# A change to a kernel

A Trainium2 kernel in raw Bass. Each change is traced through the code before it is run; then its result is given, and at the end why.

## The inputs

From the reference program:

~~~python
D_MODEL = 1024
BATCH = 1
SEQ = 256
DEPTH = 1
POOL_WIDTH = D_MODEL // 2
POOL_WINDOWS = (2, 4, 8, 16)
POOL_GROUPS = len(POOL_WINDOWS)
POOL_GC = POOL_WIDTH // POOL_GROUPS
HEAD_DIM = 64
ATTN_HEADS = (D_MODEL // 2) // HEAD_DIM
ATTN_WIDTH = ATTN_HEADS * HEAD_DIM
MOBA_BLOCK = 256
MOBA_TOPK = 3
QUERY_CHUNK = 64
ROPE_THETA = 500000.0
ROT_DIM = HEAD_DIM // 4
N_BRANCH = 2
IN_WIDTH = 2 * POOL_WIDTH + 4 * ATTN_WIDTH + N_BRANCH * D_MODEL
EPS = 1e-6
D_MIX = D_MODEL
RET_HEADS = 4
RET_DK = 128
RET_DV = 128
RET_CHUNK = 128
NSA_HEADS = 8
NSA_KV_GROUPS = 2
NSA_HPG = NSA_HEADS // NSA_KV_GROUPS
NSA_DH = 64
CMP_LEN = 32
CMP_STRIDE = 16
CMP_HID = 256
SEL_BLOCK = 64
SEL_TOPN = 16
WINDOW = 512
Q_BLOCK = 128
FORCED_SCORE = 1e9
ROPE_THETA_2 = 10000.0
PEER_HEADS = 8
PEER_NKEYS = 128
PEER_EXPERTS = PEER_NKEYS * PEER_NKEYS
PEER_TOPK = 16
PEER_DQ = 256
PEER_DHALF = PEER_DQ // 2
PEER_TOK_BLOCK = 128
NORM_EPS = 1e-6
KV_COLS = NSA_KV_GROUPS * NSA_DH
def setup_inputs(seed=0):
    out = dict(first_inputs(seed))
    for name, value in second_inputs(seed + 1).items():
        if name != "x":
            out[name + "_2"] = value
    return out
def setup_inputs(seed=0):
    import zlib
    import numpy as np
    out = dict(_drawn_inputs(seed))
    spreads = {}
    factors = {'b_ada': 8.0,
     'g_norm': 5.375,
     'pool_scale': 4.367,
     'b_ada_2': 3.038,
     'g_norm_mix_2': 7.641,
     'pe_cmp_k_2': 8.0,
     'pe_cmp_v_2': 7.079,
     'w_cmp_k1_2': 3.254,
     'b_cmp_k1_2': 8.0,
     'w_cmp_k2_2': 3.15,
     'b_cmp_v1_2': 40.959,
     'g_norm_ffn_2': 6.717,
     'g_norm_final_2': 7.839}
    for name, (base, spread) in spreads.items():
        noise = np.random.default_rng([zlib.crc32(name.encode()), seed]).standard_normal(out[name].shape)
        drawn = base * np.exp(spread * noise) if base else spread * noise
        out[name] = __import__('jax').numpy.asarray(drawn.astype(out[name].dtype))
    for name, factor in factors.items():
        out[name] = (out[name] * factor).astype(out[name].dtype)
    return out
~~~

## The kernel

This version passes the check below. Parts that the changes do not touch are left out, as marked.

~~~python
from contextlib import ExitStack
import numpy as np
import concourse.bass as bass
from concourse import mybir
F32 = mybir.dt.float32
F32R = mybir.dt.float32r
U32 = mybir.dt.uint32
ALU = mybir.AluOpType
ACT = mybir.ActivationFunctionType
AX = mybir.AxisListType.X
P = 128
T = 256
NT = T // P
D = 1024
# ... lines 15 to 17 left out
PANEL = C * 512
SLOTS = 4
H = 8
NEG = -1e30
LOWEST = -3e38
NCMP = 15
K16 = 16
# ... lines 25 to 37 stand in the diff
STREAM += [("ada1", 2, PANEL, "dve"), ("ada1", 3, PANEL, "dve"), ("ada1", 0, PANEL, "row"), ("ada1", 1, PANEL, "dve")]
STREAM += [("in1", 2, PANEL, "pe"), ("in1", 3, PANEL, "pe")]
# ... lines 40 to 50 left out
AT = {(name, i): n for n, (name, i, _, _) in enumerate(STREAM)}
ADA = [n for n, s in enumerate(STREAM) if s[3] == "dve"]
ROWS = [n for n, s in enumerate(STREAM) if s[3] == "row"]
START = 3
BLOCK_ONE = sum(n < AT["out1", 0] for n in ADA)
# ... lines 56 to 70 left out
    def high(name, i, halves=(0, 1)):
# ... lines 72 to 79 left out
    def heads(first, count, later, small={}, lag=1):
# ... lines 81 to 146 left out
    gate = ADA[-2:]
    piece = lambda k, first, last: [("sum", gate[k], c) for c in range(first, last)]
    both = lambda i: [("proj", "in2", i, t) for t in range(NT)]
# ... lines 150 to 230 left out
for k, (n, half) in enumerate(UNITS):
# ... lines 232 to 239 left out
def tables():
    f = np.float32
    tok = np.arange(T, dtype=f)
    def rope(theta, rot):
        inv = f(theta) ** (-np.arange(0, rot, 2, dtype=f) / f(rot))
        ang = (tok[:, None] * inv[None, :]).astype(f)
        both = np.stack([np.cos(ang), np.sin(ang)], 1).astype(f)
# ... lines 247 to 258 left out
    ok = (np.arange(NCMP)[None, None, :] * 16 + 31 <= (np.arange(NT)[None, :, None] * P + p[:, None, None]))
    bmask = (p[:, None] // 16 == np.arange(8)[None, :])
    sel = ((p[:, None] == np.arange(P)[None, :] % 16) & (p[:, None] < NCMP))
# ... lines 262 to 268 stand in the diff
        for t in range(T):
            lo = max(t + 1 - w, 0)
# ... lines 271 to 275 left out
    for xs in (parts, keep):
        at = 0
# ... lines 278 to 281 left out
def program(nc, d, out):
    offsets = d["offsets"]
    with ExitStack() as ctx:
# ... lines 285 to 288 left out
        sem = lambda name: ctx.enter_context(nc.semaphore(name))
        G = sb("G", P * T)
# ... lines 291 to 294 left out
        gateA, gfin, gateB = (rows[:, k * D:(k + 1) * D] for k in range(3))
        n_tab, n_keep = d["tab"].shape[1], d["keep"].shape[1]
        tab = sb("tab", n_tab + 1024)
        keep = sb("keep", n_keep)
        small = sb("small", 744)
        TMP = SLOTS * PANEL
        HALF = PANEL // 2
        over = lambda name, first, off, cols: nc.alloc_sbuf_tensor_at(name, [P, cols], F32R, offset=address[first] + 4 * off)
        gs_r = over("gs_r", "x", 0, 4 * T)
# ... lines 304 to 311 left out
        def view(tensor, off, *dims):
            n = int(np.prod(dims))
            v = tensor[:, off:off + n]
            if len(dims) == 1:
                return v
            names = "abcd"[:len(dims)]
            sizes = {names[k]: dims[k] for k in range(1, len(dims))}
# ... lines 319 to 325 stand in the diff
        ident, ones = table("ident"), table("ones")
        rope1 = table("rope1", 2, NT, 8)
        ropeR = table("ropeR", 2, NT, 64)
# ... lines 329 to 352 left out
        pbuf = [rtm(384 * k, 384) for k in range(2)] + [rows[:, 0:384]]
# ... lines 354 to 391 left out
        sq = col(4)
# ... lines 393 to 400 left out
        eq = tmp(11776, H, K16, K16)
        tv = tmp(13824, H, K16)
        tju = tmp(13952, H, K16)
# ... lines 404 to 409 stand in the diff
        w_low = [view(x, 512 * k, BATCH, P) for k in range(2)]
# ... lines 411 to 423 stand in the diff
        ps = ps[0:2] + [pair[1 + b // 2][:, (b % 2) * 512:(b % 2) * 512 + 512] for b in range(4)] + ps[2:4]
        wpair = [view(pair[1 + b], 0, BATCH, 2, P) for b in range(2)]
# ... lines 426 to 438 left out
        var_ready, rstd_ready, xn_ready = sem("var_ready"), sem("rstd_ready"), sem("xn_ready")
# ... lines 440 to 449 left out
        ret_p, ret_done, gn_var, gn_rstd = sem("ret_p"), sem("ret_done"), sem("gn_var"), sem("gn_rstd")
        sel_ready = sem("sel_ready")
# ... lines 452 to 458 stand in the diff
        up_high_ready, m_high_ready = sem("up_high_ready"), sem("m_high_ready")
        x1_high_ready, x1_low_ready = sem("x1_high_ready"), sem("x1_low_ready")
        h_high_ready, h_low_ready = sem("h_high_ready"), sem("h_low_ready")
        col_done, gelu_done = sem("col_done"), sem("gelu_done")
# ... lines 463 to 465 left out
        w_done, w_copied, z_done = sem("w_done"), sem("w_copied"), sem("z_done")
        gs_high, gs_low = sem("gs_high"), sem("gs_low")
        gate_in, gate_step, gate_full = sem("gate_in"), sem("gate_step"), sem("gate_full")
# ... lines 469 to 475 stand in the diff
            if before:
                eng.wait_ge(freed[b], before)
# ... lines 478 to 480 left out
        def bank_read(eng, s):
            b, n, _, _ = USE[s]
            eng.wait_ge(full[b], n)
# ... lines 484 to 486 left out
        def evacuated(eng, s):
            eng.wait_ge(freed[USE[s][0]], USE[s][3])
        def wait_panel(eng, n, halves=(0, 1)):
# ... lines 490 to 492 left out
        def panel_used(eng, n):
            if STREAM[n][3] == "dve":
                eng.wait_ge(acc_ready, ADA.index(n) + 1)
            elif STREAM[n][3] == "row":
                eng.wait_ge(row_full, ROWS.index(n) + 1)
            else:
                b, count, _, _ = USE[LAST_USE[n]]
                eng.wait_ge(full[b], count)
        def chained(eng, semaphore):
# ... lines 502 to 506 left out
            def link(ins):
                eng.wait_ge(semaphore, mark(ins))
            return link, mark
        i16p = ps[6][:, 0:16 * K16].rearrange("p (g k) -> p g k", g=16)
        rank_p = ps[6][:, 384:512].bitcast(U32).rearrange("p (h k) -> p h k", h=H)
# ... lines 512 to 518 stand in the diff
            at = (n % SLOTS) * PANEL
            if STREAM[n][0] in ("poolup", "attnup"):
                cols = slice(half * 512, (half + 1) * 512)
# ... lines 522 to 528 left out
        def unit_done(eng, k):
            if isinstance(UNIT_END[k], int):
                eng.wait_ge(split_part, UNIT_END[k])
# ... lines 532 to 534 left out
        def wait_low(eng, k):
            if k in POOL_UNITS:
                eng.wait_ge(split_low, 4 * (POOL_UNITS.index(k) + 1))
            else:
                eng.wait_ge(split_low_dve, DVE_UNITS.index(k) + 1)
        turned = [s for s in STEPS if s[0] == "mT"]
        def turned_high(eng, s):
            eng.wait_ge(m_high_ready, turned.index(s) + 1)
        def wq_half(h):
            n = AT[("wq", h // 2)]
            part = slice((h % 2) * HALF, (h % 2 + 1) * HALF)
            at = (n % SLOTS) * PANEL + (h % 2) * HALF
            high = view(wq_high_r, ((h + 1) % 3) * HALF, HALF)
            return n, slot[n % SLOTS][:, part], high, view(wq_low_r, at, HALF)
        def with_weights(j):
# ... lines 550 to 555 stand in the diff
        @block.sync
        def _(sp):
            sp.dma_start(c1, d["c1"]).then_inc(first_in, 16)
            loads = [(keep[:, :], d["keep"]), (c2, d["c2"]), (b1c, d["b1"]), (b2c, d["b2"]),
                     (gcol, d["g"]), (pe, d["pe"]), (cb1, d["cb1"])]
            for n, (name, i, cols, user) in enumerate(STREAM):
# ... lines 562 to 564 left out
                for half in range(2):
                    part = slice(half * (cols // 2), (half + 1) * (cols // 2))
                    sp.dma_start(slot[n % SLOTS][:, part], src[:, part]).then_inc(panel_in[n % SLOTS][half], 16)
                if n == 0:
                    sp.dma_start(xv, d["x"]).then_inc(x_in, 16)
                    for dst, src in loads:
                        sp.dma_start(dst, src).then_inc(consts_in, 16)
                if n == SLOTS:
                    sp.dma_start(tab[:, 0:n_tab], d["tab"]).then_inc(tables_in, 16)
                    sp.dma_start(gateA, d["gate1"].partition_broadcast(P)).then_inc(tables_in, 16)
                    sp.dma_start(gateB, d["gate3"].partition_broadcast(P)).then_inc(tables_in, 16)
                    sp.dma_start(gfin, d["gfin1"].partition_broadcast(P)).then_inc(tables_in, 16)
                if n == 2 * SLOTS:
                    sp.dma_start(band, d["band"]).then_inc(band_in, 16)
                    sp.dma_start(wgrp, d["wgrp"]).then_inc(band_in, 16)
                    sp.dma_start(pscale, d["pscale"].partition_broadcast(P)).then_inc(band_in, 16)
            sp.wait_ge(ring_free, 1)
            for s in range(RAW):
                sp.dma_start(raw[:, s, :], d["down"][s]).then_inc(raw_in[s], 16)
            sp.dma_start(out, xv).then_inc(x_saved, 16)
            for n in range(RAW, 2 * P):
# ... lines 586 to 594 stand in the diff
                        sp.wait_ge(w_done, NB)
                    else:
                        sp.wait_ge(gate_step, 4 * k)
                    half = slice((k % 2) * 2048, (k % 2 + 1) * 2048)
                    sp.dma_start(tab[:, 0:2048], d["ada2"][10 + k // 2][:, half]).then_inc(gate_in, 16)
            sp.wait_ge(col_done, P + 64)
# ... lines 601 to 608 stand in the diff
            sp.wait_ge(stored, 16 * 2 * NT)
        @block.gpsimd
        def _(pool):
# ... lines 612 to 614 left out
            pool.tensor_scalar(ss, ss, 1.0 / D, EPS, ALU.mult, ALU.add).then_inc(var_ready, 1)
            pool.wait_ge(var_ready, 1)
            pool.tensor_tensor(rstd, ss, half_neg[:, 0:2], ALU.pow).then_inc(rstd_ready, 1)
# ... lines 618 to 625 left out
            for t in range(NT):
                pool.wait_ge(var_ready, 2 + t)
                pool.tensor_tensor(r_pair[:, t], v_pair[:, t], half_neg[:, 0:2], ALU.pow).then_inc(rstd_ready, 1)
# ... lines 629 to 638 left out
            for u in range(43, 46):
                unit_low(u)
# ... lines 641 to 652 stand in the diff
            act.wait_ge(x_in, 16)
            for t in range(NT):
                ins = nc.scalar.activation(xn[0][:, t, :], xv[:, t, :], ACT.Square, accum_out=ss[:, t:t + 1])
            ins.then_inc(squares, 1)
            act.wait_ge(rstd_ready, 1)
            for t in range(NT):
                nc.scalar.activation(xn[0][:, t, :], xv[:, t, :], ACT.Copy, scale=rstd[:, t:t + 1]).then_inc(xn_ready, 1)
            act.wait_ge(row_full, 1)
            nc.scalar.activation(row, ps[6][0:1, :], ACT.Copy).then_inc(row_copied, 1)
            act.wait_ge(consts_in, 16 * 7)
# ... lines 663 to 669 stand in the diff
                ins.then_inc(sexp, 1)
            def x0_high_part(t, half):
                evacuated(act, ("xT", 0, t, half))
                c, tok = slice(4 * half, 4 * half + 4), slice(t * P, (t + 1) * P)
                nc.scalar.activation(x0_high[:, c, tok], hT[0][:, c, tok], ACT.Copy).then_inc(x0_high_ready, 1)
# ... lines 675 to 699 left out
            for s in STEPS:
# ... lines 701 to 704 left out
                elif kind == "xT" and s[1] > 0:
# ... lines 706 to 709 left out
                    dst, ready = (x1_high, x1_high_ready) if b == 1 else (h_high, h_high_ready)
# ... lines 711 to 799 left out
                elif kind in ("oT", "upT"):
                    src = bank_read(act, s)
                    dst = up_high[1 if kind == "oT" else 0][:, :, s[1] * P:(s[1] + 1) * P]
                    nc.scalar.activation(dst, src[:, :].rearrange("p (c n) -> p c n", c=4), ACT.Copy).then_inc(up_high_ready, 1)
                elif kind == "mT":
                    src = bank_read(act, s)
                    _, b, t, half = s
                    dst = mT_high[b][:, 4 * half:4 * half + 4, t * P:(t + 1) * P]
# ... lines 808 to 852 left out
                elif kind == "peers":
                    src = bank_read(act, s)
                    t, part = divmod(s[1], 4)
                    bank_free(nc.scalar.activation(s_all[:, t, 4 * part:4 * part + 4, :],
                                                   src[:, :].rearrange("p (g n) -> p g n", g=4), ACT.Copy), s)
                if kind == "wout":
# ... lines 859 to 862 left out
                    if b == 0:
                        act.wait_ge(xg_ready, k + 1)
                        ins = nc.scalar.activation(ps[4 + 2 * half + t][:, :], xg[:, t, c], ACT.Square, accum_out=sqg[:, t, half:half + 1])
                    ins.then_inc(squares_b, 1)
                if s == ("proj", "in2", 4, 1):
# ... lines 868 to 880 stand in the diff
                if m >= 2:
                    act.wait_ge(w_added, m - 1)
                nc.scalar.activation(w_low[m % 2], wpair[m % 2][:, :, 1, :], ACT.Copy).then_inc(w_low_copied, 1)
            def keep_weights(m):
# ... lines 885 to 887 left out
                nc.scalar.activation(Gv[:, lo:P, m * BATCH:(m + 1) * BATCH], src[:, lo:P, :], ACT.Copy).then_inc(w_copied, 1)
            nc.scalar.activation(dummy[:, 3:4], ones[:, 0:1], ACT.Gelu_apprx_tanh)
            for j in range(P):
# ... lines 891 to 893 left out
                if j == J0 - 2:
                    act.wait_ge(x_saved, 16)
                    act.wait_ge(selT_full, 1)
                    nc.scalar.activation(w_both[:, 0, :], pick[2], ACT.Copy).then_inc(picks_copied, 1)
                    nc.scalar.activation(picks, ps[4][:, :].rearrange("p (r t) -> p r t", r=2), ACT.Copy).then_inc(picks_copied, 1)
                if j == J0 - 4:
                    act.wait_ge(wexp_in, 1)
                    nc.scalar.activation(sel3[:, 2], sel3[:, 2], ACT.Exp).then_inc(wexp, 1)
# ... lines 902 to 906 left out
            act.wait_ge(w_done, NB)
            for n in range(P):
                if n >= 2:
# ... lines 910 to 922 stand in the diff
            def transposes(s, parts):
                bank = bank_to_fill(pe_, s)
                for k, src in enumerate(parts):
# ... lines 926 to 968 left out
            def products(k, outs, x_high, x_low, chunk, x_ready, thirds=(0, 1, 2)):
                _, w_high, w_low = unit_views(k)
                begins, ends = chunk == 0, UNIT_END[k] in STEPS
                if 0 in thirds:
                    pe_.wait_ge(split_high, k + 1)
                    x_ready(0)
                    for o, tok, _ in outs:
                        for c in range(4):
                            mm(o, x_high[:, chunk + c, tok], w_high[:, c, :], start=(begins and c == 0), stop=False,
                               skip_group_check=True)
# ... lines 979 to 986 left out
                for o, tok, step in outs:
                    for c in range(4):
                        ins = mm(o, x_high[:, chunk + c, tok], w_low[:, c, :], start=False, stop=(ends and c == 3),
                                 skip_group_check=True)
# ... lines 991 to 1026 left out
            for s in STEPS:
# ... lines 1028 to 1055 left out
                elif kind == "proj" and s[1] == "in1":
                    _, name, i, t = s
                    if t == 0:
                        outs = [(bank_to_fill(pe_, (*s[:3], tt)), slice(tt * P, (tt + 1) * P), (*s[:3], tt)) for tt in range(NT)]
# ... lines 1060 to 1064 left out
                elif kind in ("unit", "third"):
# ... lines 1066 to 1069 left out
                    outs = []
# ... lines 1071 to 1079 left out
                elif kind == "proj_head" or (kind == "proj" and (s[1], s[2]) in BY_ROWS):
                    _, name, i, t = s
                    step = ("proj", name, i, t)
                    n, tok, cols = AT[(name, i)], slice(t * P, (t + 1) * P), 280 if name == "in2b" else 512
# ... lines 1084 to 1109 left out
                elif kind == "score":
                    hh = s[1]
# ... lines 1112 to 1126 left out
                    else:
                        q, k = nqT[lo:lo + 64, h // 2, :], kvT[lo:lo + 64, 2 if hh < 16 else 3, h // 4, :]
                    mm(bank[:, 0:P], q[:, 0:P], k[:, 0:P], start=True, stop=True)
                    bank_full(mm(bank[:, P:3 * P], q[:, P:T], k[:, :], start=True, stop=True), s)
# ... lines 1131 to 1137 stand in the diff
                    bank_full(ins, s)
                elif kind == "pv":
                    hh = s[1]
# ... lines 1141 to 1152 left out
                    first = hh in (0, 8)
                    last = hh in (7, 23)
                    cols = slice(h * 64, (h + 1) * 64)
# ... lines 1156 to 1189 left out
                elif kind == "up":
                    _, name, t, half = s
                    if t == 0:
                        turns, place = ("upT", 0) if name == "poolup" else ("oT", 1)
                        outs = [(bank_to_fill(pe_, ("up", name, tt, half))[:, :], slice(tt * P, (tt + 1) * P), ("up", name, tt, half))
# ... lines 1195 to 1312 left out
                elif kind == "peerq":
# ... lines 1314 to 1317 left out
                    outs = [(banks[g // 2][:, (g % 2) * T:(g % 2 + 1) * T], slice(g * P, (g + 1) * P)) for g in range(4)]
                    for half in range(2):
# ... lines 1320 to 1333 left out
                        for g, (o, q) in enumerate(outs):
                            for c in range(4):
                                ins = mm(o, high[:, c, q], h_low[:, 4 * half + c, :], start=False, stop=(half == 1 and c == 3),
                                         skip_group_check=True)
# ... lines 1338 to 1341 left out
                elif kind == "peers":
                    t, part = divmod(s[1], 4)
# ... lines 1344 to 1377 left out
            for j in range(P):
                if j == J0 - 2:
                    pe_.wait_ge(sel_ready, 1)
                    for k in range(3):
                        for t in range(NT):
                            ins = nc.tensor.transpose(pick[k][:, t * P:(t + 1) * P], sel3[:, k, t, :], ident)
                    ins.then_inc(selT_full, 1)
# ... lines 1385 to 1424 stand in the diff
        @block.vector
        def _(dve):
            link, mark = chained(dve, dve_chain)
            tt, ts, stt = nc.vector.tensor_tensor, nc.vector.tensor_scalar, nc.vector.scalar_tensor_tensor
# ... lines 1429 to 1464 left out
            def ada(s):
# ... lines 1466 to 1472 left out
                part = ps[4 + k % 2][:, :] if START <= k < BLOCK_ONE else a
# ... lines 1474 to 1487 left out
            def ada_out(s):
# ... lines 1489 to 1491 left out
                part, half = divmod(i, 2)
# ... lines 1493 to 1508 left out
                else:
# ... lines 1510 to 1512 left out
                    link(ts(modA[:, blk_n, c4], modA[:, blk_n, c4], 1.0, ROOT_D if blk_n == 2 else 1.0, ALU.add, ALU.mult))
                    link(tt(modA[:, blk_n, c4], modA[:, blk_n, c4], gcol[:, blk_n, c4], ALU.mult))
# ... lines 1515 to 1522 stand in the diff
                bank_free(tt(b, src[:, 0:384], mask, ALU.add), s)
                evacuated(dve, s)
                nc.vector.tensor_reduce(mx[:, k, 0:1], b[:, 0:P], AX, ALU.max)
# ... lines 1526 to 1532 stand in the diff
                h = hh % 8
                gi = None if hh < 8 else 3 * h + (1 if hh < 16 else 2)
# ... lines 1535 to 1829 left out
            def top16(*several):
                done = [0] * len(several)
# ... lines 1832 to 1846 left out
            for t in range(NT):
# ... lines 1848 to 1852 left out
                first = vv[:, :, 0, :].unsqueeze(3).to_broadcast([P, H, K16, K16])
# ... lines 1854 to 1862 left out
                for b in range(2):
# ... lines 1864 to 1867 left out
                    link(nc.vector.tensor_reduce(sel3[:, b, t, :].rearrange("p (h k) -> p h k", h=H), eq, AX, ALU.add))
                w = sel3[:, 2, t, :].rearrange("p (h k) -> p h k", h=H)
# ... lines 1870 to 1875 stand in the diff
                link(nc.vector.tensor_reduce(sm8, w, AX, ALU.add))
# ... lines 1877 to 1882 stand in the diff
            dve.wait_ge(picks_copied, 2)
            def build(m):
# ... lines 1885 to 1903 left out
            def gate_sum(step):
# ... lines 1905 to 1910 left out
                else:
                    dve.wait_ge(gate_step, step)
                    stt(out=gate_acc[k], in0=w, scalar=scale, in1=gate_acc[k], op0=ALU.mult, op1=ALU.add).then_inc(gate_step, 1)
            def weigh_late(j):
                dve.wait_ge(gelu_done, j + 1)
                g = Gv[:, j, 0:with_weights(j)]
                tt(g, zbuf[:, 0:with_weights(j)], g, ALU.mult).then_inc(z_done, 1)
            for m in range(2):
                build(m)
            for j in range(J0, P):
                if with_weights(j):
                    weigh_late(j)
                if j in BATCH_COLUMN:
                    add_low(BATCH_COLUMN.index(j))
                if j in KEEP_COLUMN:
# ... lines 1926 to 1971 stand in the diff
    a = {k: np.asarray(v) for k, v in inputs.items()}
    tab, keep, band, offsets = tables()
# ... lines 1974 to 2015 left out
~~~

## The check

Each version is built for the chip and then run in the instruction-level simulator with its race detector on. The run must end, and the outputs must be finite and agree with the reference within bounds. A version can fail by a data race, a semaphore race, a deadlock, NaN or inf, wrong values, a read of memory that it has not written, or a refusal by the build. The simulator fills memory that was never written with NaN and refuses most reads of bytes that still belong to an earlier tile. The race detector takes semaphore waits and drains, with what follows from them, as order. Queue order serves between TensorE's matmuls and transposes, except in the row-tile case below; on another engine it does not order a compute instruction's write after an earlier compute instruction's read, whatever the distance. It also counts as data races, when nothing orders them, two engines on one PSUM bank and 32-partition quadrant, reads included; two matmuls from different row tiles of one tiling mode into one bank and quadrant; and two Pool instructions in which different Q7 cores both read or both write the same 16 partitions, the cores being counted from each operand's start partition. A wait on an engine's compute instruction covers its earlier compute instructions. Most reads of SBUF or PSUM bytes last written under another tensor's name are refused, padding included.

## Change 1, to the kernel above

~~~diff
--- before.py
+++ after.py
@@ -25,13 +25,28 @@
 RAW = 4
 SPLIT = 2
 BATCH = 4
-NB = T // BATCH
+FEW = 64
+TD = T - FEW
+REP = P // FEW
+NB = TD // BATCH
 J0 = 44
+STAGE = 8
+ROW_BUFFERS = 6
+TAKE = 8
+SUM_COLUMN = [8 + 7 * k // 4 for k in range(FEW)]
+EARLY_ROW = [100 + 2 * k for k in range(ROW_BUFFERS)]
+ROW_COLUMN = [SUM_COLUMN[k] + 1 for k in range(FEW - ROW_BUFFERS)]
+TAKE_COLUMN = [1 + k // 2 for k in range(TAKE)]
+TAKE_COLUMN += [SUM_COLUMN[TAKE * (k // TAKE - 1)] + 1 + k % TAKE for k in range(TAKE, FEW)]
+FOLD_COLUMN = 122
+LATE_ORDER = [(1, 0), (1, 1), (0, 0), (0, 1)]
 LAST_BATCH = P - 4
 GATE_LOAD = [10 + 16 * k for k in range(4)]
 GATE_SUM = [20 + 16 * k for k in range(4)]
 GATE_ROW = [48, 80]
 GATE_ADD = [54, 86]
+POOL_UP = [n for n in range(P) if n % 3 == 2]
+DVE_UP = [n for n in range(P) if n % 3 != 2]
 BATCH_COLUMN = [J0 + (LAST_BATCH - J0) * m // (NB - 1) for m in range(NB)]
 KEEP_COLUMN = BATCH_COLUMN[1:] + [LAST_BATCH + 1]
 STREAM = []
@@ -262,7 +277,8 @@
     parts = [("rope1", rope(500000.0, 16)), ("ropeR", rope(10000.0, 128)), ("ropeN", rope(10000.0, 64)),
              ("decay", decay.reshape(P, -1)), ("mask", mask), ("cmpadd", np.where(ok, 0.0, NEG).reshape(P, -1)),
              ("cmpok", ok.reshape(P, -1)), ("bmask", bmask), ("sel", sel)]
-    keep = [("ident", np.eye(P)), ("iota", np.broadcast_to(np.arange(P), (P, P))), ("ones", np.ones((P, P)))]
+    keep = [("ident", np.eye(P)), ("iota", np.broadcast_to(np.arange(P), (P, P))), ("ones", np.ones((P, P))),
+            ("lane", p[:, None] % FEW)]
     band = np.zeros((P, NT, 4, T))
     for g, w in enumerate((2, 4, 8, 16)):
         full = np.zeros((T, T))
@@ -319,7 +335,7 @@
             return v.rearrange(f"p ({' '.join(names)}) -> p {' '.join(names)}", **sizes)
         def table(name, *dims):
             at, n = offsets[name]
-            return view(keep if name in ("ident", "iota", "ones") else tab, at, *(dims or (n,)))
+            return view(keep if name in ("ident", "iota", "ones", "lane") else tab, at, *(dims or (n,)))
         slot = [view(G, k * PANEL, PANEL) for k in range(SLOTS)]
         tmp = lambda off, *dims: view(G, TMP + off, *dims)
         rtm = lambda off, *dims: view(ring, off, *dims)
@@ -404,6 +420,12 @@
         taf = tmp(14208, 2, H, K16)
         sel3 = tmp(14464, 3, NT, P)
         sm8 = tmp(15232, H)
+        stage = tmp(15360, 2, STAGE, FEW)
+        row_sum = tmp(15360, D)
+        row_buffer = [tmp(8192 + k * D, D) for k in range(ROW_BUFFERS)]
+        few = tmp(14336, D)
+        flat = view(tab, 6 * BATCH * P, P)
+        row_id, z_id, row_w, row_z = (view(tab, 6 * BATCH * P + P + FEW * k, FEW) for k in range(4))
         O1 = [view(hot_r, 512 * k, BATCH, P) for k in range(2)]
         O2 = [view(hot_r, 1024 + 1024 * k, BATCH, 2, P) for k in range(2)]
         picks = view(x, D, 2, T)
@@ -411,13 +433,16 @@
         w_both = view(w_both_r, 0, 2, T)
         gate_half = view(tab, 0, 4, 512)
         gate_acc = [view(tab, 2048 + 512 * k, 512) for k in range(2)]
-        gs = [[view(gs_r, 512 * k + 256 * part, T) for part in range(2)] for k in range(2)]
+        gs = [view(gs_r, 512 * k, 2 * TD) for k in range(2)]
         raw = view(ring, 0, RAW, D)
         wsplit = view(split_r, 0, SPLIT, 2, D)
         h_high = view(h_high_r, 0, C, T)
         h_low = view(h_low_r, 0, C, T)
         x_back, gfin2, fin = view(G, 0, NT, D), view(G, 2 * D, D), view(G, 4 * D, NT, D)
-        Gv = view(G, 0, P, T)
+        Gv = view(G, 0, P, TD)
+        z_few = nc.dram_tensor("z_few", (P, P, FEW), F32, kind="Internal").ap()
+        z_cells = z_few.rearrange("i j (f o) -> (i j f) o", o=1)
+        up_rows = d["up"].rearrange("j i d -> (j i) d")
         iota = table("iota")
         pair = [None] + [ctx.enter_context(nc.psum_tensor(f"banks{2 * b}", [P, 1024], F32)) for b in (1, 2)]
         ps = [ctx.enter_context(nc.psum_tensor(f"bank{b}", [P, 512], F32)) for b in (0, 1, 6, 7)]
@@ -452,7 +477,12 @@
         wexp, wexp_in = sem("wexp"), sem("wexp_in")
         selT_full = sem("selT_full")
         raw_in = [sem(f"raw_in{k}") for k in range(RAW)]
-        high_ready, low_ready, up_low = sem("high_ready"), sem("low_ready"), sem("up_low")
+        high_ready, low_ready = sem("high_ready"), sem("low_ready")
+        up_low_dve, up_low_pool = sem("up_low_dve"), sem("up_low_pool")
+        few_named, few_weighed, row_used = sem("few_named"), sem("few_weighed"), sem("row_used")
+        row_fetched = [sem(f"row_fetched{k}") for k in range(ROW_BUFFERS)]
+        z_stored, z_taken = ([sem(f"{name}{k}") for k in range(2)] for name in ("z_stored", "z_taken"))
+        few_moved, few_added, gate_added = sem("few_moved"), sem("few_added"), sem("gate_added")
         wq_high, wq_low, wq_done = sem("wq_high"), sem("wq_low"), sem("wq_done")
         x0_high_ready, x0_low_ready = sem("x0_high_ready"), sem("x0_low_ready")
         split_high, split_low, split_low_dve, split_part = (sem(f"split_{k}") for k in ("high", "low", "low_dve", "part"))
@@ -469,7 +499,7 @@
         sum_done, gated, y2_ready, squares2 = sem("sum_done"), sem("gated"), sem("y2_ready"), sem("squares2")
         out_ready, stored = sem("out_ready"), sem("stored")
         ring_free = sem("ring_free")
-        def row_buffer(hh):
+        def head_buffer(hh):
             return hh % 2 if hh < H else hh % 3
         def bank_to_fill(eng, s):
             b, _, before, _ = USE[s]
@@ -512,7 +542,7 @@
         best_p = ps[7][:, P:P + H]
         second_p = ps[6][:, 256:256 + H * K16].rearrange("p (h k) -> p h k", h=H)
         pick = [ps[4][:, 0:T], ps[4][:, T:2 * T], ps[5][:, 0:T]]
-        zbuf = ps[6][:, 0:T]
+        zbuf = ps[6][:, 0:TD]
         iota_p = ps[7][:, 0:P]
         def unit_views(k):
             n, half = UNITS[k]
@@ -550,6 +580,11 @@
             return BATCH * sum(column < j for column in KEEP_COLUMN)
         def late_columns(j):
             return sum(with_weights(k) > 0 for k in range(j + 1))
+        def wait_up_low(eng, n):
+            if n in POOL_UP:
+                eng.wait_ge(up_low_pool, POOL_UP.index(n) + 1)
+            else:
+                eng.wait_ge(up_low_dve, DVE_UP.index(n) + 1)
         def before_weights(m):
             return KEEP_COLUMN[m] + 1
         block = ctx.enter_context(nc.Block())
@@ -586,9 +621,13 @@
                 if n - RAW < P:
                     sp.wait_ge(low_ready, n - RAW + 1)
                 else:
-                    sp.wait_ge(up_low, n - RAW - P + 1)
+                    wait_up_low(sp, n - RAW - P)
                 src = d["down"][n] if n < P else d["up"][n - P]
                 sp.dma_start(raw[:, n % RAW, :], src).then_inc(raw_in[n % RAW], 16)
+                if n % STAGE == (RAW - 1) % STAGE and RAW + STAGE <= n < P + RAW:
+                    m = (n - RAW) // STAGE
+                    sp.wait_ge(gelu_done, STAGE * (m + 1))
+                    sp.dma_start(z_few[:, m * STAGE:(m + 1) * STAGE, :], stage[:, m % 2]).then_inc(z_stored[m % 2], 16)
                 if n - RAW - P in GATE_LOAD:
                     k = GATE_LOAD.index(n - RAW - P)
                     if k == 0:
@@ -601,8 +640,7 @@
             sp.wait_ge(x_saved, 16)
             sp.dma_start(x_back, out).then_inc(x_reloaded, 16)
             sp.dma_start(gfin2, d["gfin2"].partition_broadcast(P)).then_inc(x_reloaded, 16)
-            for k in range(2 * NT):
-                t, half = divmod(k, 2)
+            for k, (t, half) in enumerate(LATE_ORDER):
                 c = slice(half * 512, (half + 1) * 512)
                 sp.wait_ge(out_ready, k + 1)
                 sp.dma_start(out[:, t, c], fin[:, t, c]).then_inc(stored, 16)
@@ -641,12 +679,42 @@
             for t in range(NT):
                 pool.wait_ge(var_ready, 4 + t)
                 pool.tensor_tensor(rstd[:, t:t + 1], ss[:, t:t + 1], half_neg[:, 0:1], ALU.pow).then_inc(rstd_ready, 1)
+            def fetch_row(k):
+                b = k % ROW_BUFFERS
+                if k == 0:
+                    pool.wait_ge(few_named, 3 * REP)
+                    pool.wait_ge(selT_full, 1)
+                if k >= ROW_BUFFERS:
+                    pool.wait_ge(row_used, k - ROW_BUFFERS + 1)
+                pool.indirect_dma_start(row_buffer[b], None, up_rows,
+                                        bass.IndirectOffsetOnAxis(ap=row_id.bitcast(U32)[:, k:k + 1], axis=0)).then_inc(row_fetched[b], 16)
+            def take(k):
+                m = k // TAKE
+                if k == 0:
+                    for half in range(2):
+                        pool.wait_ge(z_stored[half], 16 * (P // STAGE // 2))
+                if k % TAKE == 0 and m >= 2:
+                    pool.wait_ge(few_weighed, m - 1)
+                pool.indirect_dma_start(row_z[:, k:k + 1], None, z_cells,
+                                        bass.IndirectOffsetOnAxis(ap=z_id.bitcast(U32)[:, k:k + 1], axis=0)).then_inc(z_taken[m % 2], 16)
             for j in range(P):
                 pool.wait_ge(high_ready, j + 1)
                 pool.tensor_tensor(wsplit[:, j % SPLIT, 1, :], raw[:, j % RAW, :], wsplit[:, j % SPLIT, 0, :].bitcast(F32),
                                    ALU.subtract).then_inc(low_ready, 1)
-            for t in range(NT):
-                pool.wait_ge(var_ready, 6 + t)
+                if j in EARLY_ROW:
+                    fetch_row(EARLY_ROW.index(j))
+            for n in range(P):
+                if n in POOL_UP:
+                    pool.wait_ge(high_ready, P + n + 1)
+                    pool.tensor_tensor(wsplit[:, n % SPLIT, 1, :], raw[:, n % RAW, :], wsplit[:, n % SPLIT, 0, :].bitcast(F32),
+                                       ALU.subtract).then_inc(up_low_pool, 1)
+                for k in range(FEW):
+                    if TAKE_COLUMN[k] == n:
+                        take(k)
+                if n in ROW_COLUMN:
+                    fetch_row(ROW_BUFFERS + ROW_COLUMN.index(n))
+            for k, t in enumerate((1, 0)):
+                pool.wait_ge(var_ready, 6 + k)
                 pool.tensor_tensor(rstd[:, t:t + 1], ss[:, t:t + 1], half_neg[:, 0:1], ALU.pow).then_inc(rstd_ready, 1)
         @block.scalar
         def _(act):
@@ -663,7 +731,7 @@
             nc.scalar.activation(sc2, c2, ACT.Tanh, scale=0.5).then_inc(c2_exp, 1)
             def score_exp(hh):
                 act.wait_ge(smax, hh + 1)
-                k = row_buffer(hh)
+                k = head_buffer(hh)
                 for lo, hi, part in ((0, P, 0), (P, 3 * P, 1)):
                     ins = nc.scalar.activation(pbuf[k][:, lo:hi], pbuf[k][:, lo:hi], ACT.Exp, scale=0.125,
                                                bias=nb[:, k, part:part + 1], accum_out=sm[:, k, part:part + 1])
@@ -868,13 +936,16 @@
                     act.dma_start(w2k, d["w2k"]).then_inc(w2_in, 16)
                     act.dma_start(w2v, d["w2v"]).then_inc(w2_in, 16)
             def gelu(j):
-                src, done = ps[j % 2][:, 0:T], with_weights(j)
+                src, done, m = ps[j % 2][:, 0:T], with_weights(j), j // STAGE
                 if done:
                     if with_weights(j - 1):
                         act.wait_ge(z_done, late_columns(j - 1))
-                    ins = nc.scalar.activation(zbuf[:, 0:done], src[:, 0:done], ACT.Gelu_apprx_tanh)
-                if done < T:
-                    ins = nc.scalar.activation(Gv[:, j, done:T], src[:, done:T], ACT.Gelu_apprx_tanh)
+                    nc.scalar.activation(zbuf[:, 0:done], src[:, 0:done], ACT.Gelu_apprx_tanh)
+                if done < TD:
+                    nc.scalar.activation(Gv[:, j, done:TD], src[:, done:TD], ACT.Gelu_apprx_tanh)
+                if j % STAGE == 0 and m >= 2:
+                    act.wait_ge(z_stored[m % 2], 16 * (m // 2))
+                ins = nc.scalar.activation(stage[:, m % 2, j % STAGE, :], src[:, TD:T], ACT.Gelu_apprx_tanh)
                 ins.then_inc(gelu_done, 1)
             def copy_low(m):
                 act.wait_ge(w_full, m + 1)
@@ -910,13 +981,18 @@
                     act.wait_ge(col_done, P + n - 1)
                 if late_columns(n):
                     act.wait_ge(z_done, late_columns(n))
-                nc.scalar.activation(gs[n % 2][0], Gv[:, n, :], ACT.Copy).then_inc(gs_high, 1)
+                nc.scalar.activation(gs[n % 2][:, 0:TD], Gv[:, n, :], ACT.Copy).then_inc(gs_high, 1)
                 expert_high(P + n)
-            for k in range(2 * NT):
-                t, half = divmod(k, 2)
+            act.wait_ge(few_added, 2)
+            for half in range(2):
+                c = slice(half * 512, (half + 1) * 512)
+                act.wait_ge(sum_done, half + 1)
+                nc.scalar.activation(few[0:FEW, c], ps[6 + half][FEW:P, :], ACT.Copy).then_inc(few_moved, 1)
+            for k, (t, half) in enumerate(LATE_ORDER):
                 c = slice(half * 512, (half + 1) * 512)
                 act.wait_ge(y2_ready, k + 1)
-                nc.scalar.activation(fin[:, t, c], x_back[:, t, c], ACT.Square, accum_out=sq[:, k:k + 1]).then_inc(squares2, 1)
+                nc.scalar.activation(fin[:, t, c], x_back[:, t, c], ACT.Square, accum_out=sq[:, 2 * t + half:2 * t + half + 1])\
+                    .then_inc(squares2, 1)
         @block.tensor
         def _(pe_):
             mm = nc.tensor.matmul
@@ -1131,7 +1207,7 @@
                 elif kind == "pT":
                     hh = s[1]
                     pe_.wait_ge(snorm, hh + 1)
-                    p_ = pbuf[row_buffer(hh)]
+                    p_ = pbuf[head_buffer(hh)]
                     bank = bank_to_fill(pe_, s)
                     for k in range(3):
                         ins = nc.tensor.transpose(bank[:, k * P:(k + 1) * P], p_[:, k * P:(k + 1) * P], ident)
@@ -1385,40 +1461,48 @@
                 down(j)
                 if j in BATCH_COLUMN:
                     weights(BATCH_COLUMN.index(j))
+            def up_parts(n):
+                g, w = gs[n % 2], wsplit[:, n % SPLIT]
+                first, both, first_low = g[:, 0:P], g[:, P:2 * P], g[:, 2 * P:3 * P]
+                halves = [(half, slice(half * 512, (half + 1) * 512)) for half in range(2)]
+                return first, both, first_low, w, halves
             def up(n):
-                outs = [(ps[4 + 2 * t + half][:, :], slice(t * P, (t + 1) * P), slice(half * 512, (half + 1) * 512))
-                        for t in range(NT) for half in range(2)]
-                g, w = gs[n % 2], wsplit[:, n % SPLIT]
+                first, both, first_low, w, halves = up_parts(n)
                 pe_.wait_ge(gs_high, n + 1)
                 pe_.wait_ge(high_ready, P + n + 1)
-                for k, (o, tok, cols) in enumerate(outs):
-                    if n == 0 and k == 2:
-                        pe_.wait_ge(z_done, late_columns(P - 1))
-                    mm(o, g[0][:, tok], w[:, 0, cols], start=(n == 0), stop=False, skip_group_check=True)
-                pe_.wait_ge(gs_low, n + 1)
-                for o, tok, cols in outs:
-                    mm(o, g[1][:, tok], w[:, 0, cols], start=False, stop=False, skip_group_check=True)
-                pe_.wait_ge(up_low, n + 1)
-                for o, tok, cols in outs:
-                    ins = mm(o, g[0][:, tok], w[:, 1, cols], start=False, stop=False, skip_group_check=True)
+                for half, cols in halves:
+                    mm(ps[4 + half][:, :], first, w[:, 0, cols], start=(n == 0), stop=False, skip_group_check=True)
+                if n == 0:
+                    pe_.wait_ge(z_done, late_columns(P - 1))
+                pe_.wait_ge(gs_low, 2 * n + 1)
+                for half, cols in halves:
+                    mm(ps[6 + half][:, :], both, w[:, 0, cols], start=(n == 0), stop=False, skip_group_check=True)
+                pe_.wait_ge(gs_low, 2 * n + 2)
+                for half, cols in halves:
+                    mm(ps[4 + half][:, :], first_low, w[:, 0, cols], start=False, stop=False, skip_group_check=True)
+                wait_up_low(pe_, n)
+                for half, cols in halves:
+                    mm(ps[4 + half][:, :], first, w[:, 1, cols], start=False, stop=False, skip_group_check=True)
+                for half, cols in halves:
+                    ins = mm(ps[6 + half][:, :], both, w[:, 1, cols], start=False, stop=False, skip_group_check=True)
                 ins.then_inc(col_done, 1)
                 if n in GATE_ROW:
                     k = GATE_ROW.index(n)
                     pe_.wait_ge(gate_step, 8 * (k + 1))
                     mm(ps[k][:, :], ones, gate_acc[k], start=True, stop=True).then_inc(gate_full, 1)
             def last_up(n):
-                g, w = gs[n % 2], wsplit[:, n % SPLIT]
+                first, both, first_low, w, halves = up_parts(n)
                 pe_.wait_ge(gs_high, n + 1)
                 pe_.wait_ge(high_ready, P + n + 1)
-                pe_.wait_ge(gs_low, n + 1)
-                pe_.wait_ge(up_low, n + 1)
-                for t in range(NT):
-                    tok = slice(t * P, (t + 1) * P)
-                    for half in range(2):
-                        o, cols = ps[4 + 2 * t + half][:, :], slice(half * 512, (half + 1) * 512)
-                        mm(o, g[0][:, tok], w[:, 0, cols], start=False, stop=False, skip_group_check=True)
-                        mm(o, g[1][:, tok], w[:, 0, cols], start=False, stop=False, skip_group_check=True)
-                        mm(o, g[0][:, tok], w[:, 1, cols], start=False, stop=True, skip_group_check=True).then_inc(sum_done, 1)
+                pe_.wait_ge(gs_low, 2 * n + 2)
+                wait_up_low(pe_, n)
+                for half, cols in halves:
+                    mm(ps[6 + half][:, :], both, w[:, 0, cols], start=False, stop=False, skip_group_check=True)
+                    mm(ps[6 + half][:, :], both, w[:, 1, cols], start=False, stop=True, skip_group_check=True).then_inc(sum_done, 1)
+                for half, cols in halves:
+                    mm(ps[4 + half][:, :], first, w[:, 0, cols], start=False, stop=False, skip_group_check=True)
+                    mm(ps[4 + half][:, :], first_low, w[:, 0, cols], start=False, stop=False, skip_group_check=True)
+                    mm(ps[4 + half][:, :], first, w[:, 1, cols], start=False, stop=True, skip_group_check=True).then_inc(sum_done, 1)
             for n in range(P - 1):
                 up(n)
             last_up(P - 1)
@@ -1515,8 +1599,8 @@
             def head_mask(hh):
                 s = ("score", hh)
                 src = bank_read(dve, s)
-                k = row_buffer(hh)
-                used = [e for e in range(hh) if row_buffer(e) == k]
+                k = head_buffer(hh)
+                used = [e for e in range(hh) if head_buffer(e) == k]
                 if used:
                     dve.wait_ge(full[USE[("pT", used[-1])][0]], USE[("pT", used[-1])][1])
                 b = pbuf[k]
@@ -1526,7 +1610,7 @@
                 link(nc.vector.tensor_reduce(mx[:, k, 1:2], b[:, P:3 * P], AX, ALU.max))
                 ts(nb[:, k, :], mx[:, k, :], -0.125, None, ALU.mult).then_inc(smax, 1)
             def head_norm(hh):
-                k = row_buffer(hh)
+                k = head_buffer(hh)
                 dve.wait_ge(sexp, hh + 1)
                 link(nc.vector.reciprocal(rs[:, k, :], sm[:, k, :]))
                 b = pbuf[k]
@@ -1870,6 +1954,16 @@
                 link(nc.vector.tensor_copy(best_p, tv[:, :, 0]))
                 link(tt(w, tv, best_p.unsqueeze(2).to_broadcast([P, H, K16]), ALU.subtract))
             dve.sem_inc(wexp_in, 1)
+            def name_few(dst, src):
+                for r in range(REP):
+                    ins = nc.vector.tensor_copy(dst[r * FEW:(r + 1) * FEW, :], src[TD - P:P, r * FEW:(r + 1) * FEW])
+                    ins.then_inc(few_named, 1)
+            link(stt(out=flat, in0=sel3[:, 1, 1, :], scalar=float(P), in1=sel3[:, 0, 1, :], op0=ALU.mult, op1=ALU.add))
+            name_few(row_id.bitcast(U32), flat)
+            dve.wait_ge(few_named, REP)
+            link(ts(flat, sel3[:, 0, 1, :], float(P * FEW), table("lane"), ALU.mult, ALU.add))
+            link(stt(out=flat, in0=sel3[:, 1, 1, :], scalar=float(FEW), in1=flat, op0=ALU.mult, op1=ALU.add))
+            name_few(z_id.bitcast(U32), flat)
             dve.wait_ge(wexp, 1)
             for t in range(NT):
                 w = sel3[:, 2, t, :].rearrange("p (h k) -> p h k", h=H)
@@ -1877,6 +1971,7 @@
                 link(nc.vector.reciprocal(best_p, sm8))
                 link(tt(w, w, best_p.unsqueeze(2).to_broadcast([P, H, K16]), ALU.mult))
             dve.sem_inc(sel_ready, 1)
+            name_few(row_w, sel3[:, 2, 1, :])
             dve.wait_ge(selT_full, 1)
             dve.wait_ge(picks_copied, 1)
             link(tt(w_both[:, 1, :], pick[2], w_both[:, 0, :].bitcast(F32), ALU.subtract))
@@ -1926,46 +2021,81 @@
                     weigh(KEEP_COLUMN.index(j))
                 if j in BATCH_COLUMN and BATCH_COLUMN.index(j) + 2 < NB:
                     build(BATCH_COLUMN.index(j) + 2)
+            def add_row(k):
+                b, m = k % ROW_BUFFERS, k // TAKE
+                if k % TAKE == 0:
+                    part = slice(k, k + TAKE)
+                    dve.wait_ge(z_taken[m % 2], 16 * TAKE * (m // 2 + 1))
+                    dve.wait_ge(few_named, 3 * REP)
+                    tt(row_w[:, part], row_w[:, part], row_z[:, part], ALU.mult).then_inc(few_weighed, 1)
+                    dve.wait_ge(few_weighed, m + 1)
+                dve.wait_ge(row_fetched[b], 16 * (k // ROW_BUFFERS + 1))
+                if k == 0:
+                    ins = ts(row_sum, row_buffer[b], row_w[:, 0:1], None, ALU.mult)
+                else:
+                    dve.wait_ge(row_used, k)
+                    ins = stt(out=row_sum, in0=row_buffer[b], scalar=row_w[:, k:k + 1], in1=row_sum, op0=ALU.mult, op1=ALU.add)
+                ins.then_inc(row_used, 1)
             for n in range(P):
+                g = gs[n % 2]
                 dve.wait_ge(gs_high, n + 1)
-                tt(gs[n % 2][1], Gv[:, n, :], gs[n % 2][0].bitcast(F32), ALU.subtract).then_inc(gs_low, 1)
-                dve.wait_ge(high_ready, P + n + 1)
-                tt(wsplit[:, n % SPLIT, 1, :], raw[:, n % RAW, :], wsplit[:, n % SPLIT, 0, :].bitcast(F32), ALU.subtract)\
-                    .then_inc(up_low, 1)
+                tt(g[:, TD:2 * P], Gv[:, n, P:TD], g[:, P:TD].bitcast(F32), ALU.subtract).then_inc(gs_low, 1)
+                tt(g[:, 2 * P:3 * P], Gv[:, n, 0:P], g[:, 0:P].bitcast(F32), ALU.subtract).then_inc(gs_low, 1)
+                if n in DVE_UP:
+                    dve.wait_ge(high_ready, P + n + 1)
+                    tt(wsplit[:, n % SPLIT, 1, :], raw[:, n % RAW, :], wsplit[:, n % SPLIT, 0, :].bitcast(F32), ALU.subtract)\
+                        .then_inc(up_low_dve, 1)
                 for k in range(4):
                     if GATE_SUM[k] <= n < GATE_SUM[k] + 4:
                         gate_sum(4 * k + n - GATE_SUM[k])
                 if n in GATE_ADD:
                     k = GATE_ADD.index(n)
                     dve.wait_ge(gate_full, k + 1)
-                    g = gateB[:, k * 512:(k + 1) * 512]
-                    link(tt(g, ps[k][:, :], g, ALU.add))
+                    gate = gateB[:, k * 512:(k + 1) * 512]
+                    tt(gate, ps[k][:, :], gate, ALU.add).then_inc(gate_added, 1)
+                if n in SUM_COLUMN:
+                    add_row(SUM_COLUMN.index(n))
+                if n == FOLD_COLUMN:
+                    dve.wait_ge(row_used, FEW)
+                    nc.vector.tensor_copy(few[FEW:P, :], row_sum[0:FEW, :]).then_inc(few_added, 1)
+                if n == FOLD_COLUMN + 2:
+                    dve.wait_ge(few_added, 1)
+                    tt(few[FEW:P, :], few[FEW:P, :], row_sum[FEW:P, :], ALU.add).then_inc(few_added, 1)
             dve.wait_ge(x_reloaded, 32)
             link(ts(gfin2, gfin2, ROOT_D, None, ALU.mult))
+            dve.wait_ge(gate_added, 2)
+            dve.wait_ge(few_added, 2)
             def add_sum(k):
-                t, half = divmod(k, 2)
+                t, half = LATE_ORDER[k]
                 c = slice(half * 512, (half + 1) * 512)
                 dve.wait_ge(sum_done, k + 1)
-                tt(fin[:, t, c], ps[4 + k][:, :], gateB[:, c], ALU.mult).then_inc(gated, 1)
+                if t == 1:
+                    dve.wait_ge(few_moved, half + 1)
+                    tt(few[0:FEW, c], ps[6 + half][0:FEW, :], few[0:FEW, c], ALU.add).then_inc(few_added, 1)
+                    dve.wait_ge(few_added, half + 3)
+                    src = few[:, c]
+                else:
+                    src = ps[4 + half][:, :]
+                tt(fin[:, t, c], src, gateB[:, c], ALU.mult).then_inc(gated, 1)
                 dve.wait_ge(gated, k + 1)
                 tt(x_back[:, t, c], x_back[:, t, c], fin[:, t, c], ALU.add).then_inc(y2_ready, 1)
-            def variance(t):
-                dve.wait_ge(squares2, 2 * t + 2)
+            def variance(k, t):
+                dve.wait_ge(squares2, 2 * k + 2)
                 ts(ss[:, t:t + 1], sq[:, 2 * t:2 * t + 1], sq[:, 2 * t + 1:2 * t + 2], D * EPS, ALU.add, ALU.add).then_inc(var_ready, 1)
-            def final(t, half):
+            def final(k, t, half):
                 c = slice(half * 512, (half + 1) * 512)
-                dve.wait_ge(rstd_ready, 6 + t)
+                dve.wait_ge(rstd_ready, 6 + k)
                 stt(out=fin[:, t, c], in0=x_back[:, t, c], scalar=rstd[:, t:t + 1], in1=gfin2[:, c], op0=ALU.mult, op1=ALU.mult)\
                     .then_inc(out_ready, 1)
             for k in range(3):
                 add_sum(k)
-            variance(0)
+            variance(0, 1)
             add_sum(3)
-            final(0, 0)
-            variance(1)
-            final(0, 1)
+            final(0, 1, 0)
+            variance(1, 0)
+            final(0, 1, 1)
             for half in range(2):
-                final(1, half)
+                final(1, 0, half)
 def kernel(**inputs):
     import concourse.bacc as bacc
     from concourse.bass_utils import run_bass_kernel_spmd
~~~

### Trace

1. The diff in order.
- Constants: FEW=64, TD=192, REP=2, NB=48, STAGE=8, ROW_BUFFERS=6, TAKE=8, plus the column lists SUM_COLUMN, EARLY_ROW, ROW_COLUMN, TAKE_COLUMN, POOL_UP and DVE_UP.
- `keep` gains a one-column "lane" table.
- New views of G: `stage`, `row_sum`, `row_buffer`, `few`. New views of tab: `flat`, `row_id`, `z_id`, `row_w`, `row_z`.
- `gs` becomes two [P, 384] views, `Gv` becomes P x 192, and the DRAM tensor `z_few` is added.
- Semaphores: `up_low` is split, and `z_stored`, `z_taken`, `row_fetched` and others are added. `row_buffer(hh)` is renamed `head_buffer`, and `zbuf` narrows to TD.
- SP: stores from `stage` to `z_few`, and a late output order.
- Pool: indirect row fetches, cell takes and a third of the up low parts.
- Act: `gelu` writes `stage`, and a PSUM move into `few`.
- PE: `up` uses the operands first, both and first_low on banks 4 to 7.
- DVE: `name_few`, `add_row`, folds and final order.

2. Space in G. G has 32768 columns, and TMP = 4 x 4096 = 16384 with C=8. `Gv` ends at 128 x 192 = 24576, which is tmp 8192. `row_buffer` covers tmp 8192 to 14336, `few` 14336 to 15360, and `stage` and `row_sum` 15360 to 16384, which is exactly the end. Does `stage` hit live routing data? `sm8` sits at 15232 and ends at 15240, and `sel3` ends there too, so the printed routing views stay below `stage`. Other users of that area are in lines left out.

3. Batches. NB=48 with BATCH=4 covers tokens 0 to 191. KEEP_COLUMN ends at 125, so `with_weights(127)` is 192 = TD, and `if done < TD` then skips the Gv write. `zbuf[:, 0:192]` matches. Column j of `Gv` now reaches a given address later than under the 256-wide layout, so `gelu`'s column-by-column overlay of the slots moves later.

4. Names of the few. Tokens 192 to 255 are partitions 64 to 127 of t=1. `src[TD - P:P, r * FEW:(r + 1) * FEW]` is rows 64:128, columns 64r to 64r+64. It lands on partitions 0:64 for r=0 and 64:128 for r=1. The row id is j*128+i and the cell id is i*8192 + j*64 + lane, below 2^20, so fp32 holds it exactly. That matches `z_few` (i, j, f) and `up_rows`. `few_named` reaches 2, 4, 6, and `wait_ge(few_named, REP)` orders the rewrite of `flat` after its readers.

5. Act `gelu`. For j=0 to 7 it writes `stage[:, 0, j, :]`, and for j=8 to 15 `stage[:, 1, j % 8, :]`. At j=16, m=2 and the line `act.wait_ge(z_stored[m % 2], 16 * (m // 2))` becomes a wait for `z_stored[0]` to reach 16. The increment of `gelu_done` sits on the stage activation, last of the three, so a wait on it covers the earlier two. The question is who gives those first 16.

6. SP store. The line is `if n % STAGE == (RAW - 1) % STAGE and RAW + STAGE <= n < P + RAW`. With RAW=4 and STAGE=8 it is n % 8 == 3 and 12 <= n < 132. The candidates of `range(RAW, 2 * P)` with n % 8 == 3 are 11, 19, 27, up to 131.
- n=11 would give m = (11-4)//8 = 0, but 12 <= 11 is false, so it is skipped.
- n=19 gives m = 15//8 = 1: waits `gelu_done` 16, then increments `z_stored[1]`.
- n=27 gives m = 23//8 = 2: waits `gelu_done` 24, then increments `z_stored[0]`.
- n=131 gives m = 127//8 = 15.

So there are 15 stores, m=1 to 15, and none for m=0.

7. Could something else raise `z_stored[0]`? The only printed increment is `.then_inc(z_stored[m % 2], 16)` in that store. The semaphores are new with this diff, so unchanged lines cannot name them. The first increment of `z_stored[0]` therefore is m=2's, behind `sp.wait_ge(gelu_done, 24)`.

8. Follow the run. Act completes j=0 to 15, so `gelu_done` is 16. SP at n=19 passes and stores m=1, giving `z_stored[1]`=16. Act at j=16 blocks on `z_stored[0]` >= 16. SP runs to n=27 and blocks on `gelu_done` >= 24. Act must pass j=16 to raise `gelu_done` to 17. The Trainium skill's PSUM page states that the ScalarE queue is strict FIFO, so no later gelu can go round the wait. Act and SP wait on each other with no third party able to help. PE then stops when the two down banks are not freed, and Pool and DVE starve behind.

9. The tail would also stop: Pool's `take(0)` waits for 16 * (16 // 2) = 128 on both semaphores, while `z_stored[0]` could at most reach 7 x 16 = 112. This is the same missing store seen a second time.

10. Remaining places, briefly.
- PE: `both` = columns 128:256, high and low of tokens 128 to 191, so bank 6 partitions 0:64 and 64:128 sum to the full product. Act moves rows 64:128 to `few[0:64]` and DVE adds rows 0:64, after `sum_done` half+1, which bank 6+half meets since `last_up` closes those banks first.
- `add_row(0)` writes `row_sum` over `stage` after `z_taken`, which follows both `z_stored` waits in Pool.
- Takes for k=56 to 63 fall at columns 93 to 100, before the sum at column 106.
- `tensor_copy(few[FEW:P, :], row_sum[0:FEW, :])` has one input, and the following add has both inputs at partition 64.
- Rows 6 on: `fetch_row` waits `row_used` k-5, raised at SUM_COLUMN[k-6], and is issued one column later.

11. Weighing. The arithmetic elsewhere holds up where printed. The missing m=0 store is fixed by constants and does not depend on a schedule. It is met at column 16 of the down phase, before any of the row fetching begins. The forecast is that the run stops with ScalarE at the `z_stored[0]` wait and SP at the `gelu_done` 24 wait.

Verdict before the run: it deadlocks (chance of passing: 3 in 100).

### Result

The version deadlocked.

~~~text
DeadlockException: Deadlock detected!
simulate(): machine quiescent with 24 timeline(s) still parked — deadlock:
  core 0 I-1067: parked on SemWait { wait: SyncWait { sync_type: semaphore, id: 175, ant_name: Some("high_ready"), wait_mode: sem_ge_imm, wait_value: Some(20), wait_reg: None }, receive_overhead_ns: 35 }
  core 0 I-14294: parked on SemWait { wait: SyncWait { sync_type: semaphore, id: 168, ant_name: Some("wexp"), wait_mode: sem_ge_imm, wait_value: Some(1), wait_reg: None }, receive_overhead_ns: 7 }
[cut]
~~~

## Trying a fix

Step 6 found it: the lower bound of 12 drops the store at n=11. The cut message fits: `wexp` 1 lies beyond ScalarE's column 16, and `high_ready` 20 likely beyond its left-out lookahead. Correction to step 8: SP stops earlier, at n=23, needing `low_ready` 20. Repair must admit n=11.

~~~diff
--- before.py
+++ after.py
@@ -625,5 +625,5 @@
                 src = d["down"][n] if n < P else d["up"][n - P]
                 sp.dma_start(raw[:, n % RAW, :], src).then_inc(raw_in[n % RAW], 16)
-                if n % STAGE == (RAW - 1) % STAGE and RAW + STAGE <= n < P + RAW:
+                if n % STAGE == (RAW - 1) % STAGE and RAW + STAGE - 1 <= n < P + RAW:
                     m = (n - RAW) // STAGE
                     sp.wait_ge(gelu_done, STAGE * (m + 1))
~~~

At n=11 the index (11-4)//8 is 0, so block 0 is stored after `gelu_done` 8, with rows through 11 already requested. Sixteen stores then give each `z_stored` semaphore eight increments of 16: 128, as `take(0)` needs. The upper bound still admits n=131. The remaining risk is a fault hidden behind column 16, in the indirect fetches or in scratch overlaps whose other users are left out; the printed counts agree. Chance of passing: 80 in 100.

The patched version passed the check.

The run confirms that admitting n=11 ends the deadlock, and that nothing hidden behind column 16 fails in the simulator; it was not run on a chip. The patch cures the fault: it makes the store that was lost. It gives up no part of the change; SP now also holds at n=11 for `gelu_done` 8. A lower bound of `RAW <= n` would serve as well. The `high_ready` reading rested on left-out lines, and was marked likely.

## Why change 1 failed

The rule that decides the case is the code's own semaphore arithmetic: a counted wait needs increments that add up to its count, and none of these may depend on what comes after the wait. A chip would hang too: the Trainium skill's page Debugging Trainium Hangs lists unsatisfiable semaphore waits as a usual cause.

Before the change, `gelu` wrote only to `Gv` and `zbuf`. It had no stage buffer to drain and no wait on a store, and SP's load loop had no wait on `gelu_done` at these lines.

The trace in hindsight. The verdict was right, by the right cause. Steps 6 and 7 decided it, and step 9 recounts correctly.

Step 8 is false in "SP runs to n=27 and blocks on `gelu_done` >= 24": SP stands at n=23, since the message shows `high_ready` 20 unmet and Pool raises `low_ready` to 20 only after it. If ScalarE raises `high_ready`, as its left-out `expert_high` suggests, the cycle runs through Pool, against "Act and SP wait on each other" and against Pool only starving behind; that no third party is able to help stays true. Step 11 repeats the slip in "SP at the `gelu_done` 24 wait".

Two slips change no conclusion: in step 2 `sel3` ends at 15232, where `sm8` begins, and in step 6 the candidates with n % 8 == 3 go on to 251, 131 being the last that the guard admits.

Step 8's remark on PE and the down banks rests on left-out lines. The second stop of step 9 has the same source and is gone in the patched version. That pass also settles step 2's doubt about left-out users of the area, for the simulator only.

To carry over. When a guard decides on which trips of a loop a semaphore is raised, enumerate its first and last trips against the waits' counts; then, to name where each engine parks, follow the loop's own earlier waits as well.
